# A change to a kernel

A Trainium2 kernel in Tile. Each change is traced through the code before it is run; then its result is given, and at the end why.

## The inputs

From the reference program:

~~~python
D_MODEL = 1024
BATCH = 1
SEQ = 256
DEPTH = 1
N_HEADS_ATT = 8
HEAD_DIM_ATT = 64
ATT_WIDTH = N_HEADS_ATT * HEAD_DIM_ATT
MOBA_BLOCK = 256
MOBA_TOPK = 3
MOBA_QCHUNK = 16
N_HEADS_RW = 8
HEAD_DIM_RW = 64
RW_WIDTH = N_HEADS_RW * HEAD_DIM_RW
DECAY_LORA = 64
ICLR_LORA = 64
VMIX_LORA = 32
RW_SHIFT_WIDTH = 3 * RW_WIDTH + DECAY_LORA + ICLR_LORA
IN_WIDTHS = (ATT_WIDTH, ATT_WIDTH, ATT_WIDTH, ATT_WIDTH, RW_SHIFT_WIDTH, RW_WIDTH, D_MODEL, D_MODEL)
D_IN = 4 * ATT_WIDTH + RW_SHIFT_WIDTH + RW_WIDTH + 2 * D_MODEL
RMS_EPS = 1e-6
GN_EPS = 64e-5
L2_EPS = 1e-12
NEG_INF = -1e30
kernel_name = "hybrid_moba_rwkv7_gated_block"
_drawn_inputs = setup_inputs
def setup_inputs(seed: int = 0) -> dict:
    key = jax.random.key(seed)
    ks = jax.random.split(key, 24)
    f32 = jnp.float32
    L, D, Lv = DEPTH, D_MODEL, DEPTH - 1
    def nrm(k, shape, scale):
        return jax.random.normal(k, shape, f32) * scale
    return {
        "x": nrm(ks[0], (BATCH, SEQ, D), 1.0),
        "norm_pre": 1.0 + nrm(ks[1], (L, D), 0.05),
        "norm_post": 1.0 + nrm(ks[2], (L, D), 0.05),
        "w_in": nrm(ks[3], (L, D, D_IN), D ** -0.5),
        "rw_mu": jax.random.uniform(ks[4], (L, RW_SHIFT_WIDTH), f32, 0.0, 1.0),
        "rw_w0": jax.random.uniform(ks[5], (L, RW_WIDTH), f32, -6.0, 0.5),
        "rw_w_up": nrm(ks[6], (L, DECAY_LORA, RW_WIDTH), 0.1 * DECAY_LORA ** -0.5),
        "rw_a0": nrm(ks[7], (L, RW_WIDTH), 0.5),
        "rw_a_up": nrm(ks[8], (L, ICLR_LORA, RW_WIDTH), 0.5 * ICLR_LORA ** -0.5),
        "rw_k_k": 0.85 + nrm(ks[9], (L, RW_WIDTH), 0.05),
        "rw_k_a": 1.0 + nrm(ks[10], (L, RW_WIDTH), 0.05),
        "rw_r_k": nrm(ks[11], (L, RW_WIDTH), 0.1),
        "rw_ln_g": 1.0 + nrm(ks[12], (L, RW_WIDTH), 0.05),
        "rw_ln_b": nrm(ks[13], (L, RW_WIDTH), 0.02),
        "rw_vmix_down": nrm(ks[14], (Lv, D, VMIX_LORA), D ** -0.5),
        "rw_vmix_mu": jax.random.uniform(ks[15], (Lv, VMIX_LORA), f32, 0.0, 1.0),
        "rw_vmix_up": nrm(ks[16], (Lv, VMIX_LORA, RW_WIDTH), 0.5 * VMIX_LORA ** -0.5),
        "rw_vmix0": nrm(ks[17], (Lv, RW_WIDTH), 0.5),
        "w_up_att": nrm(ks[18], (L, ATT_WIDTH, D), ATT_WIDTH ** -0.5),
        "w_up_rw": nrm(ks[19], (L, RW_WIDTH, D), RW_WIDTH ** -0.5),
        "w_out": nrm(ks[20], (L, D, D), D ** -0.5),
    }
def setup_inputs(seed=0):
    import zlib
    import numpy as np
    out = dict(_drawn_inputs(seed))
    spreads = {}
    factors = {'rw_w_up': 8.0, 'rw_ln_b': 4.428}
    for name, (base, spread) in spreads.items():
        noise = np.random.default_rng([zlib.crc32(name.encode()), seed]).standard_normal(out[name].shape)
        drawn = base * np.exp(spread * noise) if base else spread * noise
        out[name] = __import__('jax').numpy.asarray(drawn.astype(out[name].dtype))
    for name, factor in factors.items():
        out[name] = (out[name] * factor).astype(out[name].dtype)
    return out
~~~

## The kernel

This version passes the check below. Lines that stand in the diff are not repeated here, as marked.

~~~python
from contextlib import ExitStack
import concourse.bass as bass
import concourse.tile as tile
from concourse import mybir
from concourse.masks import make_identity
from concourse._compat import with_exitstack
F32 = mybir.dt.float32
F32R = mybir.dt.float32r
I32 = mybir.dt.int32
AF = mybir.ActivationFunctionType
ALU = mybir.AluOpType
PSUM = bass.MemoryType.PSUM
DRAM = bass.MemoryType.DRAM
P = 128
T = 256
D = 1024
KD = D // P
NP = 4
C = 64
NCH = T // C
DECAY_SCALE = 0.6065306597126334
RMS_EPS = 1e-6
GN_EPS = 64e-5
BIG = 1e33
DMA_SLOTS, SUB_STEPS = 3, 2
LOOKAHEAD = 3
PV_NPRE, PV_MU, PV_W0, PV_A0, PV_KK, PV_KA, PV_RK, PV_LNG, PV_LNB = 0, 8, 21, 25, 29, 33, 37, 41, 45
PV_N = 49
@with_exitstack
def block_kernel(ctx: ExitStack, tc: tile.TileContext, x, wp, pv, lora, npost, out, dbg=None):
    nc = tc.nc
    const = ctx.enter_context(tc.tile_pool(name="const", bufs=1))
    wraw_p = ctx.enter_context(tc.tile_pool(name="wraw", bufs=4))
    whi_p = ctx.enter_context(tc.tile_pool(name="whi", bufs=3))
    wlo_p = ctx.enter_context(tc.tile_pool(name="wlo", bufs=3))
    tmp = ctx.enter_context(tc.tile_pool(name="tmp", bufs=2))
    ps_mm = ctx.enter_context(tc.tile_pool(name="ps_mm", bufs=3, space=PSUM))
    ps_sm = ctx.enter_context(tc.tile_pool(name="ps_sm", bufs=5, space=PSUM))
    dram = ctx.enter_context(tc.tile_pool(name="dscratch", bufs=1, space=DRAM))
    def mmps():
        return ps_mm.tile([P, 512], F32, name="mmps")
    def smps():
        return ps_sm.tile([P, 512], F32, name="smps")
    def ct(shape, name, dt=F32):
        return const.tile(shape, dt, name=name)
# ... lines 46 to 63 stand in the diff
    make_identity(nc, ident)
    eps_rms = ct([P, 1], "eps_rms")
    nc.gpsimd.memset(eps_rms, RMS_EPS)
    eps_gn = ct([P, 1], "eps_gn")
    nc.gpsimd.memset(eps_gn, GN_EPS)
    onesb = ct([P, P], "onesb")
    nc.gpsimd.memset(onesb, 0.0)
    nc.gpsimd.memset(onesb[0:64, 0:64], 1.0)
    nc.gpsimd.memset(onesb[64:128, 64:128], 1.0)
    cent = ct([P, 64], "cent")
    for h in range(2):
        nc.gpsimd.tensor_scalar(out=cent[64 * h:64 * h + 64, :], in0=ident[64 * h:64 * h + 64, 64 * h:64 * h + 64],
                                scalar1=1.0, scalar2=-1.0 / 64, op0=ALU.mult, op1=ALU.add)
    msk = ct([P, P], "msk")
    nc.gpsimd.memset(msk, 1.0)
    for h in range(2):
        nc.gpsimd.affine_select(out=msk[64 * h:64 * h + 64, 0:64], in_=msk[64 * h:64 * h + 64, 0:64], pattern=[[1, 64]],
                                compare_op=ALU.is_gt, fill=0.0, base=0, channel_multiplier=-1)
        nc.gpsimd.affine_select(out=msk[64 * h:64 * h + 64, 64:128], in_=msk[64 * h:64 * h + 64, 64:128], pattern=[[1, 64]],
                                compare_op=ALU.is_ge, fill=0.0, base=0, channel_multiplier=-1)
    rst = ct([P, T], "rst")
    nc.gpsimd.memset(rst, 1.0)
    nc.gpsimd.memset(rst.rearrange("p (c t) -> p c t", c=NCH)[:, :, 0:1], 0.0)
    dist = ct([P, T], "dist")
    nc.gpsimd.iota(dist, pattern=[[-1, T]], base=P, channel_multiplier=1, allow_small_or_imprecise_dtypes=True)
    nc.gpsimd.affine_select(out=dist, in_=dist, pattern=[[-1, T]], compare_op=ALU.is_ge, fill=BIG, base=P, channel_multiplier=1)
    qsc = ct([P, NP], "qsc")
    for h in range(8):
        nc.gpsimd.memset(qsc[64 * (h % 2):64 * (h % 2) + 64, h // 2:h // 2 + 1], -0.125 * 2.0 ** (h + 1))
    omu = ct([P, 13], "omu")
    nc.vector.tensor_scalar(out=omu, in0=pvt[:, PV_MU:PV_MU + 13], scalar1=-1.0, scalar2=1.0, op0=ALU.mult, op1=ALU.add)
    oka = ct([P, 4], "oka")
# ... lines 96 to 110 stand in the diff
        nc.tensor.matmul(out=o, lhsT=lh, rhs=rh, start=first, stop=False)
        nc.tensor.matmul(out=o, lhsT=lh, rhs=rl, start=False, stop=False)
# ... lines 113 to 138 stand in the diff
        for k in range(KD):
            mm3(ps[:, 0:T], hi[:, k * P:(k + 1) * P], lo[:, k * P:(k + 1) * P], hh[:, k, :], hl[:, k, :], k == 0, k == KD - 1)
        return ps[:, 0:T]
    def shift(ps, m, dst):
        nc.scalar.activation(out=dst, in_=ps, func=AF.Identity, scale=omu[:, m:m + 1])
        nc.vector.scalar_tensor_tensor(out=dst[:, 1:T], in0=ps[:, 0:T - 1], scalar=pvc(PV_MU, m), in1=dst[:, 1:T],
# ... lines 145 to 162 stand in the diff
    nc.gpsimd.memset(X64[96:128, :, :, 0:32], 0.0)
    wda = ct([P, T], "wda")
    sgs, aas = [], []
    def c4(ap):
        return ap.rearrange("p (c t) -> p c t", c=NCH)
    def lora_phase():
        ps = proj_tile()
        shift(ps, 12, wda)
        nc.scalar.activation(out=wda[0:64, :], in_=wda[0:64, :], func=AF.Tanh)
        for p in range(NP):
            pl = smps()
            nc.tensor.matmul(out=pl[:, 0:T], lhsT=lor[0:64, p * P:(p + 1) * P], rhs=wda[0:64, :], start=True, stop=True)
            sg = tt([P, T], "sg", bufs=4)
            nc.scalar.activation(out=sg, in_=pl[:, 0:T], func=AF.Sigmoid, bias=pvc(PV_W0, p))
            pa = smps()
            nc.tensor.matmul(out=pa[:, 0:T], lhsT=lor[64:128, p * P:(p + 1) * P], rhs=wda[64:128, :], start=True, stop=True)
            aa = tt([P, T], "aa", bufs=4)
            nc.scalar.activation(out=aa, in_=pa[:, 0:T], func=AF.Sigmoid, bias=pvc(PV_A0, p))
            sgs.append(sg)
            aas.append(aa)
    ks, rs_, vs = [None] * NP, [None] * NP, [None] * NP
    def k_phase(p):
        ps = proj_tile()
        k = tt([P, T], "k")
        shift(ps, 4 + p, k)
        ks[p] = k
    def r_phase(p):
        ps = proj_tile()
        r = tt([P, T], "r")
        shift(ps, p, r)
        rs_[p] = r
    def v_phase(p):
        ps = proj_tile()
        v = tt([P, T], "v")
        shift(ps, 8 + p, v)
        vs[p] = v
    def pair_phase(p):
        cs = tg()
        nc.vector.tensor_tensor_scan(out=cs, data0=rst, data1=sgs[p], initial=0.0, op0=ALU.mult, op1=ALU.add)
        Gl = tt([P, NCH, C + 1], "Gl")
        nc.gpsimd.memset(Gl[:, :, 0:1], 1.0)
        nc.scalar.activation(out=Gl[:, :, 1:C + 1], in_=c4(cs), func=AF.Exp, scale=-DECAY_SCALE)
        nc.gpsimd.tensor_copy(out=Gc[:, p], in_=Gl[:, :, C:C + 1])
        gi = tg()
        nc.scalar.activation(out=gi, in_=cs, func=AF.Exp, scale=DECAY_SCALE)
        yield
        k2 = tg()
        nc.scalar.activation(out=k2, in_=ks[p], func=AF.Square, scale=pvc(PV_KK, p))
        pn = smps()
        nc.tensor.matmul(out=pn[:, 0:T], lhsT=onesb, rhs=k2, start=True, stop=True)
        rn = tg()
        nc.vector.tensor_scalar(out=rn, in0=pn[:, 0:T], scalar1=1e-24, scalar2=None, op0=ALU.max)
        nc.vector.reciprocal(out=rn, in_=rn)
        kap = tg()
        nc.scalar.activation(out=kap, in_=ks[p], func=AF.Identity, scale=pvc(PV_KK, p))
        km = tg()
# ... lines 219 to 235 stand in the diff
        pb = smps()
        nc.tensor.matmul(out=pb[:, 0:T], lhsT=onesb, rhs=rk, start=True, stop=True)
        nc.vector.tensor_tensor(out=bonv[:, p, :], in0=pb[:, 0:T], in1=vs[p], op=ALU.mult)
        yield
        pvv = smps().rearrange("p (c n) -> p c n", c=8)
        for c in range(NCH):
            nc.tensor.matmul(out=pvv[64:128, c, :], lhsT=vs[p][0:64, c * C:(c + 1) * C], rhs=cent[0:64, :], start=True, stop=True)
# ... lines 243 to 260 stand in the diff
            sl = slice(64 * h, 64 * h + 64)
            ps = p4(smps())
            for p in range(NP):
                nc.tensor.transpose(out=ps[:, p, :], in_=BK[sl, p, c, C * h:C * h + P], identity=ident[sl, sl])
            nc.scalar.copy(out=BKt[:, c, h], in_=ps)
    def inverse_phase():
        dn = dram.tile([64, 32, 32], F32, name="dn")
        dx = dram.tile([64, 32, 32], F32, name="dx")
        dt_ = dram.tile([64, 32, 32], F32, name="dt")
# ... lines 270 to 276 stand in the diff
        nc.gpsimd.memset(tb, 0.0)
        nc.gpsimd.memset(tb.rearrange("b s t -> b (s t)")[:, 0:1024:33], 1.0)
        for c in range(DMA_SLOTS):
            if c < NCH - 1:
                bkt_phase(c)
            yield
        for s in range(31):
            n = 31 - s
            pr = tg()[0:64, 0:n * (s + 1)].rearrange("b (t j) -> b t j", j=s + 1)
            nc.vector.tensor_tensor(out=pr, in0=fl[:, s, s + 1:32].unsqueeze(2).broadcast_to([64, n, s + 1]),
                                    in1=tb[:, s, 0:s + 1].unsqueeze(1).broadcast_to([64, n, s + 1]), op=ALU.mult)
            nc.vector.tensor_tensor(out=tb[:, s + 1:32, 0:s + 1], in0=tb[:, s + 1:32, 0:s + 1], in1=pr, op=ALU.add)
            if s % SUB_STEPS == SUB_STEPS - 1:
                yield
        xb = tt([P, 32, 32], "slot")[0:64]
        nc.scalar.copy(out=xb, in_=tb.rearrange("b t j -> b j t"))
        nc.scalar.dma_start(out=dx, in_=xb)
        nc.scalar.dma_start(out=dt_, in_=tb)
        for q in range(4):
            o = 32 * (q % 2)
            nc.scalar.dma_start(out=X64[32 * q:32 * q + 32, :, :, o:o + 32].rearrange("s p c t -> s (p c) t"),
                                in_=dx[16 * q:16 * q + 16].rearrange("b s t -> s b t"))
            if q % 2 == 0:
                nc.scalar.dma_start(out=X64[32 * q:32 * q + 32, :, :, 32:64].rearrange("s p c t -> s (p c) t"),
                                    in_=dt_[16 * q:16 * q + 16].rearrange("b s t -> s b t"))
        for _ in range(DMA_SLOTS):
            yield
        yps = smps().rearrange("p (q c n) -> p q c n", q=NP, c=NCH)
# ... lines 305 to 311 stand in the diff
        nc.vector.tensor_copy(out=ysb[96:128], in_=yps[96:128])
        yield
        xps = smps().rearrange("p (q c n) -> p q c n", q=NP, c=NCH)
        for p in range(NP):
            for c in range(NCH):
                for r0 in (0, 64):
                    nc.tensor.matmul(out=xps[r0:r0 + 32, p, c, :], lhsT=ysb[r0 + 32:r0 + 64, p, c, :],
                                     rhs=X64[r0 + 32:r0 + 64, p, c, 32:64], start=True, stop=True)
# ... lines 320 to 338 stand in the diff
        yield
# ... lines 340 to 366 stand in the diff
    yah = ct([P, NP, T], "yah", F32R)
    yal = ct([P, NP, T], "yal", F32R)
    def av_phase():
        pa = [mmps(), mmps()]
        for b in range(4):
            hi, lo = wblock()
            for i in range(2):
                for kk in range(2):
                    k = 2 * b + kk
                    ts = slice(i * P, (i + 1) * P)
                    wsl = slice(kk * 512, (kk + 1) * 512)
                    mm = [(hh, hi), (hl, hi), (hh, lo)]
                    for n, (a, w) in enumerate(mm):
                        nc.tensor.matmul(out=pa[i], lhsT=a[:, k, ts], rhs=w[:, wsl], start=(k == 0 and n == 0), stop=(k == KD - 1 and n == 2))
            if b < 3:
                yield
        for i in range(2):
            nc.scalar.copy(out=vtk[:, i, :], in_=pa[i])
        yield
    att_o = {}
    lgs, pts = {}, {}
    def att_scores(h):
        p, sl = h // 2, slice(64 * (h % 2), 64 * (h % 2) + 64)
        s = smps()
        nc.tensor.matmul(out=s[:, 0:P], lhsT=qT[sl, p, 0:P], rhs=kT[sl, p, 0:P], start=True, stop=True)
        nc.tensor.matmul(out=s[:, P:P + T], lhsT=qT[sl, p, P:T], rhs=kT[sl, p, :], start=True, stop=True)
        lg = tt([P, 384], "lg")
        mn = tt([P, 2], "mn", bufs=3)
        nc.vector.tensor_tensor_reduce(out=lg[:, 0:P], in0=s[:, 0:P], in1=dist[:, P:T], scale=1.0, scalar=3e38,
                                       op0=ALU.add, op1=ALU.min, accum_out=mn[:, 0:1])
        nc.vector.tensor_tensor_reduce(out=lg[:, P:P + T], in0=s[:, P:P + T], in1=dist, scale=1.0, scalar=3e38,
                                       op0=ALU.add, op1=ALU.min, accum_out=mn[:, 1:2])
        sl_ = 2.0 ** -(h + 1)
        nc.gpsimd.tensor_scalar(out=mn, in0=mn, scalar1=sl_, scalar2=None, op0=ALU.mult)
        l = tt([P, 2], "l", bufs=3)
        nc.scalar.activation(out=lg[:, 0:P], in_=lg[:, 0:P], func=AF.Exp, scale=-sl_, bias=mn[:, 0:1], accum_out=l[:, 0:1])
        nc.scalar.activation(out=lg[:, P:P + T], in_=lg[:, P:P + T], func=AF.Exp, scale=-sl_, bias=mn[:, 1:2], accum_out=l[:, 1:2])
        nc.vector.reciprocal(out=l, in_=l)
        nc.vector.tensor_scalar(out=lg[:, 0:P], in0=lg[:, 0:P], scalar1=l[:, 0:1], scalar2=None, op0=ALU.mult)
        nc.vector.tensor_scalar(out=lg[:, P:P + T], in0=lg[:, P:P + T], scalar1=l[:, 1:2], scalar2=None, op0=ALU.mult)
        lgs[h] = lg
    def att_transpose(h):
        tp = smps()
        for b in range(3):
            nc.tensor.transpose(out=tp[:, b * P:(b + 1) * P], in_=lgs[h][:, b * P:(b + 1) * P], identity=ident)
        pts[h] = tt([P, 384], "pt")
        nc.scalar.copy(out=pts[h], in_=tp[:, 0:384])
    def att_values(h):
        p, sl = h // 2, slice(64 * (h % 2), 64 * (h % 2) + 64)
        pt = pts[h]
        if h % 2 == 0:
            att_o[p] = smps()
        o = att_o[p]
        nc.tensor.matmul(out=o[sl, 0:T], lhsT=vtk[:, 0, h * 64:(h + 1) * 64], rhs=pt[:, 0:T], start=True, stop=False)
        nc.tensor.matmul(out=o[sl, P:T], lhsT=vtk[:, 1, h * 64:(h + 1) * 64], rhs=pt[:, T:384], start=False, stop=True)
        if h % 2 == 1:
            att_o[p] = tt([P, T], "sg", bufs=4)
            nc.scalar.copy(out=att_o[p], in_=o[:, 0:T])
    def att_phase():
        for h in range(10):
            if h < 8:
                att_scores(h)
            if 1 <= h < 9:
                att_transpose(h - 1)
            if h >= 2:
                att_values(h - 2)
            yield
    def silu(ps, sg):
        nc.scalar.activation(out=sg, in_=ps, func=AF.Sigmoid)
        nc.vector.tensor_tensor(out=sg, in0=ps, in1=sg, op=ALU.mult)
        return sg
# ... lines 438 to 455 stand in the diff
        nc.scalar.activation(out=dst, in_=proj_tile(), func=AF.Sigmoid)
    def up_pair(j0, yh, yl, done):
        hi, lo = wblock()
        for j in range(2):
            ps = mmps()[:, 0:T]
            for k in range(NP):
                ws = slice((j * NP + k) * P, (j * NP + k + 1) * P)
                mm3(ps, hi[:, ws], lo[:, ws], yh[:, k, :], yl[:, k, :], k == 0, k == NP - 1)
            done(j0 + j, ps)
    def ua(j):
        return uac[j // NP][:, j % NP, :]
    grw = []
    def up_att_done(j, ps):
        nc.vector.tensor_tensor(out=ua(j), in0=ps, in1=ua(j), op=ALU.mult)
    def up_rw_done(j, ps):
        g = grw[0][:, j, :]
        nc.vector.tensor_tensor(out=g, in0=ps, in1=g, op=ALU.mult)
        nc.vector.tensor_tensor(out=g, in0=g, in1=ua(j), op=ALU.add)
        split(g, us[0][:, j, :], us[1][:, j, :])
    class Lane:
        def __init__(self):
            self.gens = []
        def step(self):
            n = 0
            while self.gens:
                g, rate = self.gens[0]
                if n >= rate:
                    return
                try:
                    next(g)
                    n += 1
                except StopIteration:
                    self.gens.pop(0)
        def drain(self):
            while self.gens:
                self.step()
    rw, att = Lane(), Lane()
    def main():
        lora_phase()
        yield
        for p in range(NP):
            k_phase(p)
            yield
            r_phase(p)
            yield
# ... lines 501 to 507 stand in the diff
            nc.scalar.activation(out=qT[:, p, :], in_=ps, func=AF.Identity, scale=qsc[:, p:p + 1])
            yield
            ps = proj_tile()
            nc.scalar.copy(out=kT[:, p, :], in_=ps)
            if p == 0:
                att.gens.append((att_phase(), 1))
            yield
        for p in range(NP):
            at = att_o[p]
            nc.vector.tensor_tensor(out=at, in0=at, in1=silu(proj_tile(), tg()), op=ALU.mult)
# ... lines 518 to 526 stand in the diff
                gate(ua(j + n))
                yield
            up_pair(j, yah, yal, up_att_done)
            yield
        grw.append(ct([P, 3, NCH, T], "BK").rearrange("p a c t -> p (a c) t"))
        for j in range(KD):
# ... lines 533 to 541 stand in the diff
            yield
    for _ in main():
        for lane in (rw, att):
            lane.step()
    uh, ul = us
    res = [ct([P, D], "SVE"), ct([P, D], "SVO")]
    for i in range(2):
# ... lines 549 to 585 stand in the diff
    import numpy as np
    a = {k: np.asarray(v) for k, v in inputs.items()}
    w = a["w_in"][0].reshape(KD, P, -1)
    feat = lambda c0: w[:, :, c0:c0 + P].transpose(1, 0, 2).reshape(P, 1024)
    wide = lambda m, c0, b: m[2 * b:2 * b + 2, :, c0:c0 + 512].transpose(1, 0, 2).reshape(P, 1024)
    blocks = [feat(2048 + 1536)]
    for p in range(NP):
        for c0 in (2048 + 512, 2048, 2048 + 1024):
            blocks.append(feat(c0 + p * P))
    blocks += [wide(w, 1024, b) for b in range(4)]
    for p in range(NP):
        for c0 in (0, 512):
            blocks.append(feat(c0 + p * P))
    for c0 in (1536, 3712):
        for p in range(NP):
            blocks.append(feat(c0 + p * P))
    ups = []
    for n in ("w_up_att", "w_up_rw"):
        u = a[n][0].reshape(NP, P, KD, P)
        ups.append([u[:, :, j:j + 2].transpose(1, 2, 0, 3).reshape(P, 1024) for j in range(0, KD, 2)])
    for j in range(0, KD, 2):
        blocks += [feat(4224 + (j + n) * P) for n in range(2)]
        blocks.append(ups[0][j // 2])
    blocks += [feat(5248 + j * P) for j in range(KD)] + ups[1]
    wo = a["w_out"][0].reshape(KD, P, D)
    blocks += [wide(wo, n * 512, b) for n in range(2) for b in range(4)]
    wp = np.stack(blocks)
    cols = [a[n][0].reshape(-1, P) for n in ("norm_pre", "rw_mu", "rw_w0", "rw_a0", "rw_k_k", "rw_k_a", "rw_r_k", "rw_ln_g", "rw_ln_b")]
    pv = np.concatenate(cols, axis=0).T
    return {
        "x": a["x"][0],
        "wp": wp,
        "pv": np.ascontiguousarray(pv),
        "lora": np.concatenate([a["rw_w_up"][0], a["rw_a_up"][0]], axis=0),
        "npost": a["norm_post"][0],
    }
def kernel(**inputs):
    import concourse.bacc as _bacc
    from concourse.bass_utils import run_bass_kernel_spmd as _run
    nc = _bacc.Bacc("TRN2", target_bir_lowering=False, num_devices=1)
    arrays, args = {}, []
    for name, a in pack(inputs).items():
        arrays[f"in_{name}_dram"] = a
        args.append(nc.dram_tensor(f"in_{name}_dram", a.shape, mybir.dt.from_np(a.dtype), kind="ExternalInput").ap())
    out = nc.dram_tensor("out_0_dram", (T, D), F32, kind="ExternalOutput").ap()
    with tile.TileContext(nc) as tc:
        block_kernel(tc, *args, out)
    r = _run(nc, [arrays], core_ids=[0])
    return r.results[0]["out_0_dram"].reshape(1, T, D)
~~~

## The check

Each version is built for the chip and then run in the instruction-level simulator with its race detector on. The run must end, and the outputs must be finite and agree with the reference within bounds. A version can fail by a data race, a semaphore race, a deadlock, NaN or inf, wrong values, a read of memory that it has not written, or a refusal by the build. The simulator fills memory that was never written with NaN and refuses most reads of bytes that still belong to an earlier tile. Tile gives a tile its slot at its first write; tiles of one tag take their slots in the order in which the code first writes them, while other ready work may be reordered; a deadlock over slots is found when the kernel is built.

## Change 1, to the kernel above

~~~diff
--- before.py
+++ after.py
@@ -46,18 +46,16 @@
     def tt(shape, name, dt=F32, bufs=None):
         return tmp.tile(shape, dt, name=name, **({} if bufs is None else {"bufs": bufs}))
     def tg():
-        return tmp.tile([P, T], F32, name="gen", bufs=12)
+        return tmp.tile([P, T], F32, name="gen", bufs=10)
     def p4(ps):
         return ps[:, 0:NP * C].rearrange("p (q n) -> p q n", q=NP)
-    xt = []
+    nc.scalar.preload_act_table_set("sqrt_and_others")
+    xt = [tt([P, D], "slot") for _ in range(2)]
     for i in range(2):
-        t_ = tt([P, D], "slot")
-        (nc.sync if i == 0 else nc.scalar).dma_start(out=t_, in_=x[i * P:(i + 1) * P, :])
-        xt.append(t_)
+        nc.sync.dma_start(out=xt[i], in_=x[i * P:(i + 1) * P, :])
     pvt = ct([P, PV_N], "pvt")
     nc.scalar.dma_start(out=pvt, in_=pv)
     lor = ct([P, 512], "lor")
-    nc.scalar.dma_start(out=lor, in_=lora)
     def pvc(off, j):
         return pvt[:, off + j:off + j + 1]
     ident = ct([P, P], "ident")
@@ -96,15 +94,22 @@
     nc.vector.tensor_scalar(out=oka, in0=pvt[:, PV_KA:PV_KA + 4], scalar1=-1.0, scalar2=1.0, op0=ALU.mult, op1=ALU.add)
     ready = []
     issued = [0]
+    last_split = []
+    def split_tiles(b):
+        if b >= wp.shape[0] - 4:
+            return last_split.pop(0)
+        return whi_p.tile([P, 1024], F32R, name="whi"), wlo_p.tile([P, 1024], F32R, name="wlo")
     def wblock():
         while len(ready) < LOOKAHEAD and issued[0] < wp.shape[0]:
             raw = wraw_p.tile([P, 1024], F32, name="wraw")
             nc.sync.dma_start(out=raw, in_=wp[issued[0]])
             issued[0] += 1
-            hi = whi_p.tile([P, 1024], F32R, name="whi")
-            nc.scalar.copy(out=hi, in_=raw)
-            lo = wlo_p.tile([P, 1024], F32R, name="wlo")
-            nc.vector.tensor_tensor(out=lo, in0=raw, in1=hi, op=ALU.subtract)
+            hi, lo = split_tiles(issued[0] - 1)
+            n = 4 if issued[0] == 1 else 1
+            for q in range(n):
+                qs = slice(q * 1024 // n, (q + 1) * 1024 // n)
+                nc.scalar.copy(out=hi[:, qs], in_=raw[:, qs])
+                nc.vector.tensor_tensor(out=lo[:, qs], in0=raw[:, qs], in1=hi[:, qs], op=ALU.subtract)
             ready.append((hi, lo))
         return ready.pop(0)
     def mm3(o, lh, ll, rh, rl, first, last):
@@ -113,26 +118,28 @@
         nc.tensor.matmul(out=o, lhsT=ll, rhs=rh, start=False, stop=last)
     hh = ct([P, KD, T], "hh", F32R)
     hl = ct([P, KD, T], "hl", F32R)
-    ss = ct([P, 2], "ss")
+    ss = ct([P, 4], "ss")
     rs = ct([P, 2], "rs")
-    sq = ct([P, D], "ybh")
-    nc.scalar.activation(out=sq, in_=xt[0], func=AF.Square, accum_out=ss[:, 0:1])
-    sq2 = ct([P, D], "ybl")
-    nc.vector.scalar_tensor_tensor(out=sq2, in0=xt[1], scalar=1.0, in1=xt[1], op0=ALU.mult, op1=ALU.mult, accum_out=ss[:, 1:2])
-    xs = []
+    sq = [tt([P, NCH, P], "ar").rearrange("p a b -> p (a b)") for _ in range(2)]
     for i in range(2):
-        nc.scalar.activation(out=rs[:, i:i + 1], in_=ss[:, i:i + 1], func=AF.Sqrt, scale=1.0 / D, bias=eps_rms)
+        nc.scalar.activation(out=sq[0], in_=xt[i][:, 0:512], func=AF.Square, accum_out=ss[:, 2 * i:2 * i + 1])
+        nc.vector.scalar_tensor_tensor(out=sq[1], in0=xt[i][:, 512:D], scalar=1.0, in1=xt[i][:, 512:D], op0=ALU.mult, op1=ALU.mult,
+                                       accum_out=ss[:, 2 * i + 1:2 * i + 2])
+        nc.vector.tensor_tensor(out=rs[:, i:i + 1], in0=ss[:, 2 * i:2 * i + 1], in1=ss[:, 2 * i + 1:2 * i + 2], op=ALU.add)
+        nc.scalar.activation(out=rs[:, i:i + 1], in_=rs[:, i:i + 1], func=AF.Sqrt, scale=1.0 / D, bias=eps_rms)
         nc.vector.reciprocal(out=rs[:, i:i + 1], in_=rs[:, i:i + 1])
-        xsi = xt[i]
-        nc.vector.tensor_scalar(out=xsi, in0=xt[i], scalar1=rs[:, i:i + 1], scalar2=None, op0=ALU.mult)
-        xs.append(xsi)
-    for j in range(KD):
-        ps = smps()
-        for i in range(2):
-            nc.tensor.transpose(out=ps[:, i * P:(i + 1) * P], in_=xs[i][:, j * P:(j + 1) * P], identity=ident)
-        nc.scalar.activation(out=hh[:, j, :], in_=ps[:, 0:T], func=AF.Copy if False else AF.Identity, scale=pvc(PV_NPRE, j))
-        nc.vector.scalar_tensor_tensor(out=hl[:, j, :], in0=ps[:, 0:T], scalar=pvc(PV_NPRE, j), in1=hh[:, j, :],
-                                       op0=ALU.mult, op1=ALU.subtract)
+    for j in range(0, KD, 2):
+        cs_ = slice(j * P, (j + 2) * P)
+        nc.scalar.activation(out=xt[0][:, cs_], in_=xt[0][:, cs_], func=AF.Copy if False else AF.Identity, scale=rs[:, 0:1])
+        nc.vector.tensor_scalar(out=xt[1][:, cs_], in0=xt[1][:, cs_], scalar1=rs[:, 1:2], scalar2=None, op0=ALU.mult)
+        for jj in (j, j + 1):
+            ps = smps()
+            for i in range(2):
+                nc.tensor.transpose(out=ps[:, i * P:(i + 1) * P], in_=xt[i][:, jj * P:(jj + 1) * P], identity=ident)
+            nc.scalar.activation(out=hh[:, jj, :], in_=ps[:, 0:T], func=AF.Identity, scale=pvc(PV_NPRE, jj))
+            nc.vector.scalar_tensor_tensor(out=hl[:, jj, :], in0=ps[:, 0:T], scalar=pvc(PV_NPRE, jj), in1=hh[:, jj, :],
+                                           op0=ALU.mult, op1=ALU.subtract)
+    nc.scalar.dma_start(out=lor, in_=lora)
     def proj_tile():
         hi, lo = wblock()
         ps = mmps()
@@ -145,18 +152,18 @@
                                        op0=ALU.mult, op1=ALU.add)
     ARE = ct([P, NP, NCH, P], "ARE")
     ARO = ct([P, NP, NCH, P], "ARO")
-    BAR = ct([P, NP, NCH, P], "BAR")
+    SCE = ct([P, NP, NCH, P], "SCE")
+    SCO = ct([P, NP, NCH, P], "SCO")
     BK = ct([P, NP, NCH, 3 * C], "BK")
     BKt = ct([P, 3, 2, NP, C], "BKt")
     SVE = ct([P, NCH, NP, C], "SVE")
     SVO = ct([P, NCH, NP, C], "SVO")
-    UVE = ct([P, NCH, NP, C], "ybh")
-    UVO = ct([P, NCH, NP, C], "ybl")
+    UVE = ct([P, NCH, NP, C], "UVE")
+    UVO = ct([P, NCH, NP, C], "UVO")
     X64 = ct([P, NP, NCH, C], "X64")
     Gc = ct([P, NP, NCH, 1], "Gc")
     bonv = ct([P, NP, T], "bonv")
-    osb = ct([P, NP, T], "osb")
-    var = ct([P, NP, T], "var")
+    gz = ct([P, NP, T], "gz")
     nc.gpsimd.memset(SVE[0:64, 0], 0.0)
     nc.gpsimd.memset(SVO[64:128, 0], 0.0)
     nc.gpsimd.memset(X64[32:64, :, :, 0:32], 0.0)
@@ -219,17 +226,17 @@
         nc.scalar.activation(out=km, in_=aas[p], func=AF.Identity, scale=pvc(PV_KA, p), bias=oka[:, p:p + 1])
         nc.vector.tensor_tensor(out=km, in0=km, in1=ks[p], op=ALU.mult)
         yield
-        for h, dst in ((0, ARE), (1, ARO)):
-            sl = slice(64 * h, 64 * h + 64)
-            nc.vector.scalar_tensor_tensor(out=dst[sl, p, :, 0:C], in0=c4(kap)[sl], scalar=-1.0, in1=Gl[sl, :, 0:C],
-                                           op0=ALU.mult, op1=ALU.mult)
-            nc.vector.tensor_tensor(out=dst[sl, p, :, C:2 * C], in0=c4(rs_[p])[sl], in1=Gl[sl, :, 1:C + 1], op=ALU.mult)
+        ar = tt([P, NCH, P], "ar")
+        nc.vector.scalar_tensor_tensor(out=ar[:, :, 0:C], in0=c4(kap), scalar=-1.0, in1=Gl[:, :, 0:C], op0=ALU.mult, op1=ALU.mult)
+        nc.vector.tensor_tensor(out=ar[:, :, C:2 * C], in0=c4(rs_[p]), in1=Gl[:, :, 1:C + 1], op=ALU.mult)
+        nc.sync.dma_start(out=ARE[0:64, p], in_=ar[0:64])
+        nc.sync.dma_start(out=ARO[64:128, p], in_=ar[64:128])
         yield
         nc.vector.tensor_tensor(out=BK[:, p, :, C:2 * C], in0=c4(km), in1=c4(gi), op=ALU.mult)
         nc.vector.tensor_tensor(out=kap, in0=kap, in1=aas[p], op=ALU.mult)
         nc.vector.tensor_tensor(out=gi, in0=gi, in1=rn, op=ALU.mult)
         nc.vector.tensor_tensor(out=BK[:, p, :, 0:C], in0=c4(kap), in1=c4(gi), op=ALU.mult)
-        nc.gpsimd.tensor_copy(out=BK[64:128, p, :, 2 * C:3 * C], in_=BK[64:128, p, :, 0:C])
+        nc.sync.dma_start(out=BK[64:128, p, :, 2 * C:3 * C], in_=BK[64:128, p, :, 0:C])
         yield
         rk = tg()
         nc.vector.scalar_tensor_tensor(out=rk, in0=rs_[p], scalar=pvc(PV_RK, p), in1=km, op0=ALU.mult, op1=ALU.mult)
@@ -243,18 +250,16 @@
             nc.tensor.matmul(out=pvv[0:64, c, :], lhsT=vs[p][64:128, c * C:(c + 1) * C], rhs=cent[64:128, :], start=True, stop=True)
         for sl, a, b in ((slice(64, 128), SVE, UVE), (slice(0, 64), SVO, UVO)):
             nc.scalar.copy(out=a[sl, :, p, :], in_=pvv[sl, 0:NCH, :])
-            nc.gpsimd.tensor_copy(out=b[sl, :, p, :], in_=a[sl, :, p, :])
-        yield
-        for h, kd in ((0, ARE), (1, ARO)):
+            nc.sync.dma_start(out=b[sl, :, p, :], in_=a[sl, :, p, :])
+        yield
+        for h, kd, sct in ((0, ARE, SCE), (1, ARO, SCO)):
             bs = slice(64 * h, 64 * h + 64)
             kr = slice(64 - 64 * h, 128 - 64 * h)
             sc = smps().rearrange("p (c n) -> p c n", c=NCH)
             for c in range(NCH):
-                nc.tensor.matmul(out=sc[:, c, :], lhsT=BK[bs, p, c, C * h:C * h + P], rhs=kd[bs, p, c, :], start=True, stop=True)
-            nc.scalar.copy(out=BAR[bs, p, :, 0:C], in_=sc[bs, :, 0:C])
-            nc.vector.tensor_tensor(out=BAR[bs, p, :, C:P], in0=sc[bs, :, C:P],
-                                    in1=msk[bs, C:P].unsqueeze(1).broadcast_to([64, NCH, C]), op=ALU.mult)
-            nc.vector.tensor_tensor(out=kd[kr, p], in0=sc[kr], in1=msk[kr, :].unsqueeze(1).broadcast_to([64, NCH, P]), op=ALU.mult)
+                nc.tensor.matmul(out=sc[:, c, :], lhsT=BK[bs, p, c, C * h:C * h + P], rhs=ar[bs, c, :], start=True, stop=True)
+            nc.vector.tensor_tensor(out=sct[:, p], in0=sc, in1=msk.unsqueeze(1).broadcast_to([P, NCH, P]), op=ALU.mult)
+            nc.sync.dma_start(out=kd[kr, p], in_=sct[kr, p])
             yield
     def bkt_phase(c):
         for h in range(2):
@@ -270,7 +275,7 @@
         for q in range(4):
             o = 32 * (q % 2)
             nc.sync.dma_start(out=dn[16 * q:16 * q + 16].rearrange("b s t -> s b t"),
-                              in_=BAR[32 * q:32 * q + 32, :, :, o:o + 32].rearrange("s p c t -> s (p c) t"))
+                              in_=[SCE, SCO][q // 2][32 * q:32 * q + 32, :, :, o:o + 32].rearrange("s p c t -> s (p c) t"))
         fl = tt([P, 32, 32], "slot")[0:64]
         nc.sync.dma_start(out=fl, in_=dn)
         tb = tt([P, 32, 32], "slot")[0:64]
@@ -305,7 +310,7 @@
         for p in range(NP):
             for c in range(NCH):
                 for r0 in (0, 64):
-                    nc.tensor.matmul(out=yps[r0 + 32:r0 + 64, p, c, :], lhsT=BAR[r0:r0 + 32, p, c, 32:64], rhs=X64[r0:r0 + 32, p, c, 32:64],
+                    nc.tensor.matmul(out=yps[r0 + 32:r0 + 64, p, c, :], lhsT=[SCE, SCO][r0 // 64][r0:r0 + 32, p, c, 32:64], rhs=X64[r0:r0 + 32, p, c, 32:64],
                                      start=True, stop=True)
         ysb = tt([P, NP, NCH, 32], "ysb", bufs=1)
         nc.scalar.copy(out=ysb[32:64], in_=yps[32:64])
@@ -320,19 +325,19 @@
         nc.scalar.copy(out=X64[0:32, :, :, 32:64], in_=xps[0:32])
         nc.vector.tensor_copy(out=X64[64:96, :, :, 32:64], in_=xps[64:96])
         yield
-    EV = (slice(0, 64), ARE, SVE, UVE, slice(64, 128))
-    OD = (slice(64, 128), ARO, SVO, UVO, slice(0, 64))
+    EV = (slice(0, 64), ARE, SVE, UVE, SCE)
+    OD = (slice(64, 128), ARO, SVO, UVO, SCO)
     def chunk_phase(c):
         w = p4(smps())
         for p in range(NP):
-            for fs, AR, SV, UV, vr in (EV, OD):
+            for fs, AR, SV, UV, SC in (EV, OD):
                 nc.tensor.matmul(out=w[fs, p, :], lhsT=AR[:, p, c, 0:C], rhs=SV[:, c, p, :], start=True, stop=True)
         wsb = p4(tg())
         nc.scalar.copy(out=wsb, in_=w)
         yield
         u = p4(smps())
         for p in range(NP):
-            for fs, AR, SV, UV, vr in (EV, OD):
+            for fs, AR, SV, UV, SC in (EV, OD):
                 nc.tensor.matmul(out=u[fs, p, :], lhsT=X64[fs, p, c, :], rhs=wsb[fs, p, :], start=True, stop=True)
         nc.scalar.copy(out=UVE[0:64, c], in_=u[0:64])
         nc.vector.tensor_copy(out=UVO[64:128, c], in_=u[64:128])
@@ -340,27 +345,39 @@
         if c < NCH - 1:
             s = p4(smps())
             for p in range(NP):
-                for h, (fs, AR, SV, UV, vr) in enumerate((EV, OD)):
+                for h, (fs, AR, SV, UV, SC) in enumerate((EV, OD)):
                     nc.tensor.matmul(out=s[fs, p, :], lhsT=BKt[:, c, h, p, :], rhs=UV[:, c, p, :], start=True, stop=True)
-            for fs, AR, SV, UV, vr in (EV, OD):
+            for fs, AR, SV, UV, SC in (EV, OD):
                 gc = Gc[fs, :, c, :].broadcast_to([64, NP, C])
                 dst = SV[fs, c + 1]
                 nc.vector.tensor_tensor(out=dst, in0=s[fs], in1=SV[fs, c], op=ALU.add)
                 nc.vector.tensor_tensor(out=dst, in0=dst, in1=gc, op=ALU.mult)
         o = p4(smps())
         for p in range(NP):
-            for fs, AR, SV, UV, vr in (EV, OD):
+            for fs, AR, SV, UV, SC in (EV, OD):
                 nc.tensor.matmul(out=o[fs, p, :], lhsT=SV[:, c, p, :], rhs=AR[:, p, c, C:2 * C], start=True, stop=False)
-                nc.tensor.matmul(out=o[fs, p, :], lhsT=UV[fs, c, p, :], rhs=BAR[fs, p, c, C:2 * C], start=False, stop=True)
+                nc.tensor.matmul(out=o[fs, p, :], lhsT=UV[fs, c, p, :], rhs=SC[fs, p, c, C:2 * C], start=False, stop=True)
+        osb, o2 = p4(tg()), p4(tg())
+        nc.scalar.activation(out=o2, in_=o, func=AF.Square)
+        nc.scalar.copy(out=osb, in_=o)
+        tails.append((c, osb, o2))
+        yield
+    tails = []
+    def norm_chunk(c, osb, o2):
         ts = slice(c * C, (c + 1) * C)
-        nc.vector.tensor_copy(out=osb[:, :, ts], in_=o)
-        yield
-        o2 = p4(tg())
-        nc.scalar.activation(out=o2, in_=osb[:, :, ts], func=AF.Square)
         vps = p4(smps())
         nc.tensor.matmul(out=vps, lhsT=onesb, rhs=o2, start=True, stop=True)
-        nc.scalar.copy(out=var[:, :, ts], in_=vps)
-        yield
+        rv = o2
+        nc.scalar.activation(out=rv, in_=vps, func=AF.Sqrt, scale=1.0 / 64, bias=eps_gn)
+        nc.vector.reciprocal(out=rv, in_=rv)
+        nc.vector.tensor_tensor(out=osb, in0=osb, in1=rv, op=ALU.mult)
+        nc.vector.tensor_tensor(out=osb, in0=osb, in1=gz[:, :, ts], op=ALU.mult)
+        nc.vector.tensor_tensor(out=osb, in0=osb, in1=bonv[:, :, ts], op=ALU.add)
+        split(osb, yb[0][:, :, ts], yb[1][:, :, ts])
+    def norm_phase():
+        while tails:
+            norm_chunk(*tails.pop(0))
+            yield
     qT = ct([P, NP, T], "qT")
     kT = ct([P, NP, T], "kT")
     vtk = ct([P, 2, 512], "vtk")
@@ -438,18 +455,6 @@
     def split(src, hi, lo):
         nc.scalar.copy(out=hi, in_=src)
         nc.vector.tensor_tensor(out=lo, in0=src, in1=hi, op=ALU.subtract)
-    zrw = []
-    def norm_phase():
-        nc.scalar.activation(out=var, in_=var, func=AF.Sqrt, scale=1.0 / 64, bias=eps_gn)
-        for p in range(NP):
-            o = osb[:, p, :]
-            nc.vector.reciprocal(out=var[:, p, :], in_=var[:, p, :])
-            nc.vector.tensor_tensor(out=o, in0=o, in1=var[:, p, :], op=ALU.mult)
-            nc.scalar.activation(out=o, in_=o, func=AF.Identity, scale=pvc(PV_LNG, p), bias=pvc(PV_LNB, p))
-            nc.vector.tensor_tensor(out=o, in0=o, in1=bonv[:, p, :], op=ALU.add)
-            nc.vector.tensor_tensor(out=o, in0=o, in1=zrw[p], op=ALU.mult)
-            split(o, yb[0][:, p, :], yb[1][:, p, :])
-        yield
     uac = []
     yb, us = [], []
     def gate(dst):
@@ -501,7 +506,7 @@
             v_phase(p)
             rw.gens.append((pair_phase(p), 2))
             yield
-        rw.gens += [(inverse_phase(), 1)] + [(chunk_phase(c), 1) for c in range(NCH)]
+        rw.gens += [(inverse_phase(), 1)] + [(chunk_phase(c), 1) for c in range(NCH)] + [(norm_phase(), 1)]
         yield from av_phase()
         for p in range(NP):
             ps = proj_tile()
@@ -518,9 +523,12 @@
             split(at, yah[:, p, :], yal[:, p, :])
             yield
         for p in range(NP):
-            zrw.append(silu(proj_tile(), tt([P, T], "aa", bufs=4)))
+            z = silu(proj_tile(), tg())
+            nc.scalar.activation(out=gz[:, p, :], in_=z, func=AF.Identity, scale=pvc(PV_LNG, p))
+            nc.vector.scalar_tensor_tensor(out=bonv[:, p, :], in0=bonv[:, p, :], scalar=pvc(PV_LNB, p), in1=z, op0=ALU.add, op1=ALU.mult)
             yield
         att.drain()
+        yb.extend([tt([P, NP, T], "slot", F32R) for _ in range(2)])
         uac.extend([ct([P, NP, T], "qT"), ct([P, NP, T], "kT")])
         for j in range(0, KD, 2):
             for n in range(2):
@@ -533,9 +541,6 @@
             gate(grw[0][:, j, :])
             yield
         rw.drain()
-        yb.extend([ct([P, NP, T], "ybh", F32R), ct([P, NP, T], "ybl", F32R)])
-        for _ in norm_phase():
-            pass
         us.extend([ct([P, KD, T], "ARE", F32R), ct([P, KD, T], "ARO", F32R)])
         for j in range(0, KD, 2):
             up_pair(j, yb[0], yb[1], up_rw_done)
@@ -549,37 +554,49 @@
         nc.sync.dma_start(out=res[i], in_=x[i * P:(i + 1) * P, :])
     npo = ct([P, D], "X64")
     nc.gpsimd.dma_start(out=npo, in_=npost.partition_broadcast(P))
-    yall = ct([P, 2, D], "BAR")
-    ysb_ = [[None, None], [None, None]]
-    sso = ct([P, 4], "sso")
-    for n in range(2):
-        py = [mmps(), mmps()]
-        for b in range(4):
-            hi, lo = wblock()
-            for i in range(2):
-                ts = slice(i * P, (i + 1) * P)
-                for kk in range(2):
-                    k = 2 * b + kk
-                    wsl = slice(kk * 512, (kk + 1) * 512)
-                    for m, (a, w) in enumerate([(uh, hi), (ul, hi), (uh, lo)]):
-                        nc.tensor.matmul(out=py[i], lhsT=a[:, k, ts], rhs=w[:, wsl], start=(k == 0 and m == 0), stop=(k == KD - 1 and m == 2))
-        for i in range(2):
-            y = yall[:, i, n * 512:(n + 1) * 512]
-            nc.vector.tensor_copy(out=y, in_=py[i])
-            junk = tt([P, D], "slot")[:, 0:512]
-            nc.scalar.activation(out=junk, in_=y, func=AF.Square, accum_out=sso[:, 2 * i + n:2 * i + n + 1])
-            ysb_[i][n] = y
-    for i in range(2):
+    yall = ct([P, 2, D], "SCE")
+    lt = [ct([P, 2, D], n, F32R) for n in ("hh", "hl", "SCO")] + [ct([P, 1, D], n, F32R) for n in ("qT", "kT")]
+    last_split.extend([(lt[0][:, 0], lt[2][:, 0]), (lt[0][:, 1], lt[2][:, 1]), (lt[1][:, 0], lt[3][:, 0]), (lt[1][:, 1], lt[4][:, 0])])
+    sso = ct([P, 2, 3], "sso")
+    def out_mm(ps, b, hi, lo, i, c0, n):
+        ts = slice(i * P, (i + 1) * P)
+        for kk in range(2):
+            k = 2 * b + kk
+            wsl = slice(kk * 512 + c0, kk * 512 + c0 + n)
+            for m, (a, w) in enumerate([(uh, hi), (ul, hi), (uh, lo)]):
+                nc.tensor.matmul(out=ps, lhsT=a[:, k, ts], rhs=w[:, wsl], start=(k == 0 and m == 0), stop=(k == KD - 1 and m == 2))
+    def collect(ps, i, c0, n, s):
+        junk = tt([P, 512], "ar")[:, 0:n]
+        nc.scalar.activation(out=junk, in_=ps, func=AF.Square, accum_out=sso[:, i, s:s + 1])
+        nc.vector.tensor_tensor(out=yall[:, i, c0:c0 + n], in0=ps, in1=npo[:, c0:c0 + n], op=ALU.mult)
+    def finish(i, parts):
         r = tt([P, 1], "rfin")
-        nc.vector.tensor_tensor(out=r, in0=sso[:, 2 * i:2 * i + 1], in1=sso[:, 2 * i + 1:2 * i + 2], op=ALU.add)
+        nc.vector.tensor_reduce(out=r, in_=sso[:, i, 0:parts], op=ALU.add, axis=mybir.AxisListType.X)
         nc.scalar.activation(out=r, in_=r, func=AF.Sqrt, scale=1.0 / D, bias=eps_rms)
         nc.vector.reciprocal(out=r, in_=r)
         for n in range(2):
-            y = ysb_[i][n]
             cs_ = slice(n * 512, (n + 1) * 512)
-            nc.vector.scalar_tensor_tensor(out=y, in0=y, scalar=r, in1=npo[:, cs_], op0=ALU.mult, op1=ALU.mult)
-            nc.vector.tensor_tensor(out=y, in0=y, in1=res[i][:, cs_], op=ALU.add)
-            nc.sync.dma_start(out=out[i * P:(i + 1) * P, cs_], in_=y)
+            nc.vector.scalar_tensor_tensor(out=yall[:, i, cs_], in0=yall[:, i, cs_], scalar=r, in1=res[i][:, cs_], op0=ALU.mult, op1=ALU.add)
+            (nc.sync if n == 0 else nc.scalar).dma_start(out=out[i * P:(i + 1) * P, cs_], in_=yall[:, i, cs_])
+    py = [mmps(), mmps()]
+    for b in range(4):
+        hi, lo = wblock()
+        for i in range(2):
+            out_mm(py[i], b, hi, lo, i, 0, 512)
+    for i in range(2):
+        collect(py[i], i, 0, 512, 0)
+    blocks = [wblock() for _ in range(4)]
+    ps = mmps()
+    for b in range(4):
+        out_mm(ps, b, *blocks[b], 0, 0, 512)
+    collect(ps, 0, 512, 512, 1)
+    finish(0, 2)
+    for q in range(2):
+        ps = mmps()[:, 0:T]
+        for b in range(4):
+            out_mm(ps, b, *blocks[b], 1, q * T, T)
+        collect(ps, 1, 512 + q * T, T, 1 + q)
+    finish(1, 3)
     if dbg is not None:
         dbg(nc, locals())
 def pack(inputs):
~~~

### Trace

1. The hunks in order.
- `gen` goes from 12 to 10 slots. An activation table preload is added. Both `xt` loads go on `nc.sync`, and the `lor` load moves later.
- `wblock` takes its destinations from `split_tiles`. The last four blocks use `last_split`, and block 0 is split in quarters.
- The input norm uses half rows, `ss` is [P,4], scratch is under tag `ar`, and `xt` is scaled in place by column pairs.
- `BAR` becomes `SCE`/`SCO`. `UVE`/`UVO` get their own names. `osb`/`var` give way to `gz`.
- `pair_phase` builds `ar` and fills `ARE`/`ARO`, the third `BK` block and the `UV` halves by DMA.
- `inverse_phase` and `chunk_phase` read `SCE`/`SCO`. Each chunk leaves `osb, o2` in `tails`, and `norm_phase` joins the rw lane.
- Main folds the gate into `gz` and `bonv`. `yb` moves to tag `slot`.
- The output stage reuses `hh`, `hl`, `SCO`, `qT`, `kT`, `SCE`, and finishes row half 0 before half 1.

2. Input norm. For i=0, ScalarE squares columns 0:512 into `ss[:,0]` and VectorE squares 512:1024 into `ss[:,1]`; i=1 uses columns 2 and 3. Each pair is added into `rs[:, i]` before the Sqrt. The j loop at 0, 2, 4, 6 scales 256 columns, then transposes jj=j and j+1, so every column is scaled once before its transpose. `lor` is first read in `lora_phase()`, after its later load. The Trainium skill does not say how the preload call behaves; its set holds a sqrt anchor, and no data passes through it.

3. Are `ARE` and `ARO` complete? `ARE[0:64, p]` comes from `ar[0:64]`. With h=0, `kr` is 64:128, so `ARE[64:128]` comes from `SCE[64:128]`. With h=1, `kr` is 0:64, giving `ARO[0:64]` from `SCO`, beside `ARO[64:128]` from `ar`. All 128 rows are written. Score matmuls read `ar[bs, c, :]` directly, with operands on the same partitions as `BK[bs]`. `BK[64:128]` block 2 is filled before h=1 reads columns 64:192.

4. Does the added mask change the triangular factor? `BAR[bs, p, :, 0:C]` was an unmasked copy, and `sct` is now masked with `is_gt`, which keeps t>s. The substitution reads only `fl[:, s, s + 1:32]`, and `yps` reads rows 0:32 against columns 32:64, all with t>s. The values used are the same. q=0,1 select `SCE`, q=2,3 select `SCO`, matching rows 0:64 and 64:128.

5. Might `norm_chunk` run before `yb`, `gz` or the modified `bonv` exist? A pair phase has 8 yields at rate 2, hence 4 steps. Pair 0 starts at v0's yield and ends at v1's. Pair 1 takes k2, r2, v2, k3; pair 2 takes r3, v3 and two `av` steps; pair 3 takes two `av` steps, q0 and k0. The inverse starts at q1. Its yields are 3 + 15 + 3 + 1 + 1 = 23. From q1, main has 6 yields of q/k, 4 of the attention gate and 4 of the `gz` loop: 14 in all, then `yb.extend`. The inverse is then still unfinished. Main has 12 + 8 further yields, 34 in total, while inverse plus four chunks need 23 + 12 = 35. `norm_phase` therefore runs inside `rw.drain()`. Pair 3's `bonv` write falls in q0's step, ahead of the `gz` loop.

6. The folded arithmetic. Before: (o·r·g + b + bonv)·z. Now `gz` = z·g and `bonv` = (bonv + b)·z, and the tail forms o·r·gz + bonv. These agree. `o2` is the square of the full PSUM `o`, and `rv = o2` overwrites it only after the `vps` matmul reads it.

7. Can ten `gen` slots deadlock? Each chunk takes `wsb`, then `osb` and `o2`, the last two held to `norm_phase`. At chunk 3, six are held, plus `wsb` and the two new ones: at most nine live. No other `tg()` lies in main during the chunks, since `gate` and `up_pair` use none; earlier `pr` and `silu` tiles are consumed at once. Strict rotation would be a worry: the eleventh allocation counted from chunk 0's `osb` is chunk 3's last. Slots come from a free pool instead, so freed `wsb` slots serve and nine fit in ten.

8. Tag `slot`, 2 slots. First writes run `xt[0]`, `xt[1]`, `fl`, `tb`, `xb`, then the `yb` pair. `yb` is created before `xb`, but its first write is in `rw.drain()`, after `xb`. `fl` is last read at s=30, before `xb` is written. No cycle forms. Tag `ar` has 2 slots of 2048 bytes, whose readers end within a pair or a `collect`.

9. SBUF total in bytes per partition, small tiles rounded to 32. Const: six 8192 tiles 49152, `BK` 12288, `BKt` 6144, twelve 4096 tiles 49152; `lor`, `ident`, `onesb`, `cent`, `msk`, `rst`, `dist`, `wda` 6912; small ones 576. That is 124224. Weights: 16384 + 12288 + 12288 = 40960. Tmp: `gen` 10240, `slot` 8192, `ar` 4096, `sg` and `aa` 8192, `k`/`r`/`v` 6144, `Gl` 2112, `ysb` 2048, `lg` and `pt` 6144, small ones 256, giving 47424. The total is 212608. The Trainium skill gives about 208 KiB usable after the descriptor scratch, 212992 bytes. The margin is 384 bytes; thin, but the sum is below.

10. `last_split`. With LOOKAHEAD 3, popping block k has issued k+2. At the last `up_rw` pop, k = n−9, so n−7 is issued. The first special block, n−4, is issued at the pop of n−6, after `last_split.extend`. Four pops match four pairs. Sizes: `hh`, `hl`, `SCO` are 2048 floats, and `qT`, `kT` are 1024. Their old accessors (`proj_tile`, the chunks and `ua(j)` among them) all come earlier in code, so releases cannot wait on the new blocks.

11. Output stage. `py` takes two `mmps`, collected before later ones need a slot; the bank count stays 3 + 5. Half 1 takes two tiles of 256 columns, each with its own start on k=0, m=0 and stop on k=7, m=2, in its own bank. `finish(0, 2)` reduces `sso[:, 0, 0:2]`, both written; `finish(1, 3)` reads slots 0, 1, 2, written by s=0 and 1+q. `sso[:, 0, 2]` is never read. Multiplying by `npo` first and by `r` later is the same product. `collect` has one PSUM input on VectorE, which is legal, and Tile serializes ScalarE and VectorE on that bank.

12. New DMAs. All run SBUF to SBUF on `nc.sync`, with partitions in dim 0 and one dtype. A stall behind `sct` delays later weight loads, yet `sct` needs only weights issued earlier, so the queue does not close a cycle.

13. Weighing. No line leads to a failure. The riskiest new access is the read of `yb` and `gz` in `norm_chunk`, closed by `rw.drain()` coming after `yb.extend` and the `gz` loop. Remaining doubts are the 384-byte margin and at most nine live `gen` tiles in ten slots. The forecast is that the version should pass.

Verdict before the run: it passes the check (chance of passing: 80 in 100).

### Result

The version passed the check.

## Why change 1 passed

A near version was refused by the build:

~~~text
ValueError: Not enough space for pool "tmp" with 53.3125 kb per partition, max_allocated=0 in MemoryType.SB. There was 38.53125 kb per partition left
  Pool allocated at kernel.py:36
  line 649, in kernel: block_kernel(tc, *args, out)
~~~

From that version to this one:

~~~diff
--- before.py
+++ after.py
@@ -47,5 +47,5 @@
         return tmp.tile(shape, dt, name=name, **({} if bufs is None else {"bufs": bufs}))
     def tg():
-        return tmp.tile([P, T], F32, name="gen", bufs=12)
+        return tmp.tile([P, T], F32, name="gen", bufs=10)
     def p4(ps):
         return ps[:, 0:NP * C].rearrange("p (q n) -> p q n", q=NP)
@@ -121,8 +121,8 @@
     ss = ct([P, 4], "ss")
     rs = ct([P, 2], "rs")
-    sq = tt([P, 2, 512], "pt")
+    sq = [tt([P, NCH, P], "ar").rearrange("p a b -> p (a b)") for _ in range(2)]
     for i in range(2):
-        nc.scalar.activation(out=sq[:, 0, :], in_=xt[i][:, 0:512], func=AF.Square, accum_out=ss[:, 2 * i:2 * i + 1])
-        nc.vector.scalar_tensor_tensor(out=sq[:, 1, :], in0=xt[i][:, 512:D], scalar=1.0, in1=xt[i][:, 512:D], op0=ALU.mult, op1=ALU.mult,
+        nc.scalar.activation(out=sq[0], in_=xt[i][:, 0:512], func=AF.Square, accum_out=ss[:, 2 * i:2 * i + 1])
+        nc.vector.scalar_tensor_tensor(out=sq[1], in0=xt[i][:, 512:D], scalar=1.0, in1=xt[i][:, 512:D], op0=ALU.mult, op1=ALU.mult,
                                        accum_out=ss[:, 2 * i + 1:2 * i + 2])
         nc.vector.tensor_tensor(out=rs[:, i:i + 1], in0=ss[:, 2 * i:2 * i + 1], in1=ss[:, 2 * i + 1:2 * i + 2], op=ALU.add)
@@ -529,5 +529,5 @@
             yield
         att.drain()
-        yb.extend([ct([P, NP, T], "ybh", F32R), ct([P, NP, T], "ybl", F32R)])
+        yb.extend([tt([P, NP, T], "slot", F32R) for _ in range(2)])
         uac.extend([ct([P, NP, T], "qT"), ct([P, NP, T], "kT")])
         for j in range(0, KD, 2):
@@ -567,5 +567,5 @@
                 nc.tensor.matmul(out=ps, lhsT=a[:, k, ts], rhs=w[:, wsl], start=(k == 0 and m == 0), stop=(k == KD - 1 and m == 2))
     def collect(ps, i, c0, n, s):
-        junk = tt([P, D], "slot")[:, 0:n]
+        junk = tt([P, 512], "ar")[:, 0:n]
         nc.scalar.activation(out=junk, in_=ps, func=AF.Square, accum_out=sso[:, i, s:s + 1])
         nc.vector.tensor_tensor(out=yall[:, i, c0:c0 + n], in0=ps, in1=npo[:, c0:c0 + n], op=ALU.mult)
~~~

The tightest point is SBUF space. The near version was refused because pool `tmp` needed 53.3125 KiB with 38.53125 KiB left, a shortfall of 14.78125 KiB (15136 bytes).

Three differing lines recover 15 KiB (15360 bytes):
- `gen` at `bufs=10` instead of 12 saves 2 KiB.
- Moving the squares from `tt([P, 2, 512], "pt")` to tag `ar` lets `pt` fall from 4096 to 1536 bytes in each of two slots, saving 5 KiB. `ar` already holds 2048-byte tiles.
- Taking `yb` as `tt([P, NP, T], "slot", F32R)` drops `ybh` and `ybl` from `const`, so 8 KiB more is left.

That makes `tmp` 46.3125 KiB against 46.53125 KiB left, a margin of 0.21875 KiB (224 bytes). Each saving is needed.

The sharing rule is that tiles of one tag share slots sized to the largest, and it comes from Tile's pool description. The limit comes from the message.

The reuse of `slot` is safe. `yb` is created before `xb` but first written by `split` in `norm_phase`, after `xb`; step 5's count of 34 lane steps against 35 yields puts that in `rw.drain()`. The new `junk` tag changes no size.

On a chip. No chip run of this version is shown, and a pass in the simulator leaves that open.

The trace in hindsight. The forecast was right. Step 9 decided it: its `tmp` total of 47424 bytes equals 53.3125 KiB less 7 KiB.

Step 9 is false in "The margin is 384 bytes", and step 13 repeats it as "the 384-byte margin". The message leaves 39456 bytes, plus 8192 freed, which is 47648; the true margin is 224. The step's own `const` and weight sums then imply 212832 bytes, 160 below its limit; no printed line explains those 160.

Step 13 names the `yb` and `gz` read as the riskiest access; the near run points to space.

The result settles both stated doubts for the build: the space fits, and ten `gen` slots cause no deadlock. Step 2's preload call rested on no page.

To carry over. When a change adds resident tiles and reuses tags, add up every pool in bytes with each tag at its largest tile times its slots. Where a build message prints the space left, use that figure, since the usable total here came out 160 bytes below 208 KiB by the step's sums.
